# A change to a kernel

A Trainium2 kernel in Tile. Each change is traced through the code before it is run; then its result is given, and at the end why.

## The inputs

From the reference program:

~~~python
D_MODEL = 2048
BATCH = 1
SEQ = 256
DEPTH = 1
DEC_BATCH = 8
DEC_SEQ = 8
PAST_LEN = 2048
PAGE_SIZE = 128
MIX_WIDTH = D_MODEL
GDN_HEADS = 8
GDN_DK = 128
GDN_DV = 128
RET_HEADS = 4
RET_DK = 256
RET_DV = 256
CONV_WIDTH = 4
CHUNK = 64
N_MEM = 256
MEM_HEADS = 4
MEM_HEAD_DIM = D_MODEL // MEM_HEADS
D_FF = -(-8 * D_MODEL // (3 * 256)) * 256
EPS = 1e-6
ROPE_BASE = 10000.0
GDN_QK = GDN_HEADS * GDN_DK
GDN_V = GDN_HEADS * GDN_DV
GDN_CONV_DIM = 2 * GDN_QK + GDN_V
RET_QK = RET_HEADS * RET_DK
RET_V = RET_HEADS * RET_DV
IN_WIDTH = GDN_CONV_DIM + GDN_V + 2 * GDN_HEADS + 2 * RET_QK + 2 * RET_V
kernel_name = "hybrid_gdn_retention_memory_step"
_drawn_inputs = setup_inputs
def setup_inputs(seed: int = 0) -> dict:
    key = jax.random.key(seed)
    ks = jax.random.split(key, 32)
    f32 = jnp.float32
    nrm = lambda k, shape, s: jax.random.normal(k, shape, f32) * s
    gain = lambda k, shape: 1.0 + 0.02 * jax.random.normal(k, shape, f32)
    L = DEPTH
    return {
        "x_prompt": nrm(ks[0], (BATCH, SEQ, D_MODEL), 1.0),
        "x_sample": nrm(ks[1], (DEC_BATCH, DEC_SEQ, D_MODEL), 1.0),
        "mem_prompt": nrm(ks[2], (BATCH, N_MEM, D_MODEL), 1.0),
        "cache_mem_k": nrm(ks[3], (L, DEC_BATCH, N_MEM, MEM_HEADS, MEM_HEAD_DIM), 1.0),
        "cache_mem_v": nrm(ks[4], (L, DEC_BATCH, N_MEM, MEM_HEADS, MEM_HEAD_DIM), 1.0),
        "state_gdn": nrm(ks[5], (L, DEC_BATCH, GDN_HEADS, GDN_DK, GDN_DV), 0.1),
        "state_gdn_conv": nrm(ks[6], (L, DEC_BATCH, CONV_WIDTH - 1, GDN_CONV_DIM), 1.0),
        "state_ret": nrm(ks[7], (L, DEC_BATCH, RET_HEADS, RET_DK, RET_DV), 0.1),
        "norm_mix": gain(ks[8], (L, D_MODEL)),
        "w_in": nrm(ks[9], (L, D_MODEL, IN_WIDTH), D_MODEL ** -0.5),
        "conv_w": nrm(ks[10], (L, GDN_CONV_DIM, CONV_WIDTH), CONV_WIDTH ** -0.5),
        "gdn_a_log": jnp.log(jax.random.uniform(ks[11], (L, GDN_HEADS), f32, 1.0, 16.0)),
        "gdn_dt_bias": nrm(ks[12], (L, GDN_HEADS), 0.1),
        "gdn_norm": gain(ks[13], (L, GDN_DV)),
        "ret_norm": gain(ks[14], (L, RET_V)),
        "w_out": nrm(ks[15], (L, MIX_WIDTH, D_MODEL), MIX_WIDTH ** -0.5),
        "norm_mem_in": gain(ks[16], (L, D_MODEL)),
        "norm_cross": gain(ks[17], (L, D_MODEL)),
        "w_mem_q": nrm(ks[18], (L, D_MODEL, MEM_HEADS * MEM_HEAD_DIM), D_MODEL ** -0.5),
        "w_mem_k": nrm(ks[19], (L, D_MODEL, MEM_HEADS * MEM_HEAD_DIM), D_MODEL ** -0.5),
        "w_mem_v": nrm(ks[20], (L, D_MODEL, MEM_HEADS * MEM_HEAD_DIM), D_MODEL ** -0.5),
        "w_mem_o": nrm(ks[21], (L, MEM_HEADS * MEM_HEAD_DIM, D_MODEL), (MEM_HEADS * MEM_HEAD_DIM) ** -0.5),
        "norm_ffn": gain(ks[22], (L, D_MODEL)),
        "w_gate": nrm(ks[23], (L, D_MODEL, D_FF), D_MODEL ** -0.5),
        "w_up": nrm(ks[24], (L, D_MODEL, D_FF), D_MODEL ** -0.5),
        "w_down": nrm(ks[25], (L, D_FF, D_MODEL), D_FF ** -0.5),
        "norm_final": gain(ks[26], (D_MODEL,)),
    }
def setup_inputs(seed=0):
    import zlib
    import numpy as np
    out = dict(_drawn_inputs(seed))
    spreads = {}
    factors = {'gdn_dt_bias': 3.935,
     'gdn_norm': 7.904,
     'ret_norm': 6.828,
     'norm_mem_in': 2.909,
     'norm_cross': 8.0,
     'norm_ffn': 4.269,
     'norm_final': 2.894}
    for name, (base, spread) in spreads.items():
        noise = np.random.default_rng([zlib.crc32(name.encode()), seed]).standard_normal(out[name].shape)
        drawn = base * np.exp(spread * noise) if base else spread * noise
        out[name] = __import__('jax').numpy.asarray(drawn.astype(out[name].dtype))
    for name, factor in factors.items():
        out[name] = (out[name] * factor).astype(out[name].dtype)
    return out
~~~

## The kernel

This version passes the check below. Parts that the changes do not touch are left out, as marked.

~~~python
from contextlib import ExitStack
import concourse.bass as bass
import concourse.tile as tile
from concourse import mybir
from concourse.masks import make_identity
from concourse._compat import with_exitstack
F32 = mybir.dt.float32
F32R = mybir.dt.float32r
AF = mybir.ActivationFunctionType
ALU = mybir.AluOpType
AX = mybir.AxisListType
P = 128
D = 2048
KT = D // P
NP = 256
NB = 8
NL = 8
NS = NB * NL
NT = NP + NS
GH = 8
RH = 4
RD = 256
MH = 4
MD = 512
NM = 256
DFF = 5632
EPS = 1e-6
CW = 347
CO = 344
CZ = 3 * GH * P
_C = {}
_NC = 0
# ... lines 33 to 36 left out
RT = 3 * P + NS + 2 * NS
def _constants():
    import numpy as np
    c = np.zeros((P, _NC), np.float32)
    def put(name, a):
        a = np.asarray(a, np.float64)
        lo, hi = _C[name]
        c[: a.shape[0], lo:hi] = a.reshape(a.shape[0], -1)
    i = np.arange(P)
    row, col = i[:, None], i[None, :]
    same = row // NL == col // NL
# ... lines 48 to 63 left out
    put("blkq", (row % 32) // NL == np.arange(4)[None, :])
    half = RD // 2
    lin = np.arange(half, dtype=np.float32) * np.float32(1.0 / (half - 1))
    inv = (10000.0 ** (-lin.astype(np.float64))).astype(np.float32)
    pos = np.concatenate([np.arange(NP), np.tile(np.arange(NL) + 2048, NB)]).astype(np.float32)
    ang = (inv[:, None] * pos[None, :]).astype(np.float32).astype(np.float64)
    trig = np.concatenate([np.cos(ang), np.sin(ang)], 1).astype(np.float32)
    lg = np.log1p(-np.exp2(-5.0 - np.arange(RH)))
    kd = np.zeros((P, RH, 3))
    for h in range(RH):
        kd[:, h, 0] = np.exp(lg[h] * (255 - i)) / 16
        kd[:, h, 1] = np.exp(lg[h] * (127 - i)) / 16
        kd[:, h, 2] = np.exp(lg[h] * (7 - i % NL)) / 16
    put("kdec", kd)
    put("pexp", np.tile([-0.5] * 5 + [0.5] * 5, (P, 1)))
    put("fold", (row % 32) == np.arange(16)[None, :])
    t = np.zeros((RH, P, RT), np.float32)
    r6, c6, same6 = row[:NS], col[:, :NS], same[:NS, :NS]
    for h in range(RH):
        d = np.where(row <= col, np.exp(lg[h] * np.maximum(col - row, 0)), 0) / 16
        o = np.exp(lg[h] * (col + P - row)) / 16
        t[h, :, :P], t[h, :, P : 2 * P], t[h, :, 2 * P : 3 * P] = d, o, d
        t[h, :NS, 3 * P : 3 * P + NS] = np.where(same6 & (r6 <= c6), np.exp(lg[h] * np.maximum(c6 - r6, 0)), 0) / 16
        for quad in range(2):
            for j in range(4):
                for l in range(NL):
                    t[h, 40 * j + l, 3 * P + NS + quad * NS + 32 * quad + NL * j + l] = np.exp(lg[h] * (l + 1))
    return {"consts": c, "trig": trig, "rtab": t}, [float(np.exp(lg[h] * NL)) for h in range(RH)]
@with_exitstack
def tile_hybrid_step(ctx: ExitStack, tc: tile.TileContext, I, O, gamma8):
    nc = tc.nc
    act, dve, pool, pe = nc.scalar, nc.vector, nc.gpsimd, nc.tensor
    bc = lambda ap, shape: ap.to_broadcast(shape)
    def opened(name, bufs=1, side="left"):
        st = ExitStack()
        return st, st.enter_context(tc.tile_pool(name=name, bufs=bufs, side=side, reuse_waits="tile"))
    const = ctx.enter_context(tc.tile_pool(name="const", bufs=1))
    wp = ctx.enter_context(tc.tile_pool(name="wp", bufs=3))
    sm = ctx.enter_context(tc.tile_pool(name="sm", bufs=2))
    pmm = ctx.enter_context(tc.tile_pool(name="pmm", bufs=4, space=bass.MemoryType.PSUM))
    psm = ctx.enter_context(tc.tile_pool(name="psm", bufs=4, space=bass.MemoryType.PSUM))
    def ps():
        return psm.tile([P, 512], F32, tag="ps", name="ps")
    def mm():
        return pmm.tile([P, 512], F32, tag="mm", name="mm")
    def units():
        return ((0, 0, P), (1, P, P), (2, NP, NS))
    class Weights:
        AHEAD, CUT = 4, 1
        def __init__(self):
            self.specs, self.raw, self.cutd, self.pos = [], [], [], 0
        def add(self, src, kk, cols):
            self.specs.append((src, kk, cols))
        def load(self, upto):
            while len(self.raw) < min(upto, len(self.specs)):
                src, kk, cols = self.specs[len(self.raw)]
                t = wp.tile([P, 1024], F32, tag="raw", name="raw", bufs=4)
                nc.sync.dma_start(t[:, : kk * cols], src)
                self.raw.append(t)
        def cut(self, upto):
            while len(self.cutd) < min(upto, len(self.specs)):
                i = len(self.cutd)
                self.load(i + 1)
                _, kk, cols = self.specs[i]
                n, raw = kk * cols, self.raw[i]
                hi = wp.tile([P, 1024], F32R, tag="hi", name="hi")
                lo = wp.tile([P, 1024], F32R, tag="lo", name="lo")
                act.copy(hi[:, :n], raw[:, :n])
                dve.tensor_tensor(lo[:, :n], raw[:, :n], hi[:, :n].bitcast(F32), ALU.subtract)
                self.cutd.append((hi, lo))
                self.raw[i] = None
        def next(self):
            i = self.pos
            self.pos += 1
            self.cut(i + 1 + self.CUT)
            self.load(i + 1 + self.AHEAD)
            r, self.cutd[i] = self.cutd[i], None
            return r
    W = Weights()
    class Bulk:
        def __init__(self):
            self.parts, self.last = [], None
        def add(self, name, gen):
            self.parts.append((name, gen))
        def step(self):
            if not self.parts:
                return None
            try:
                ns, ins = next(self.parts[0][1])
            except StopIteration:
                self.parts.pop(0)
                return 0.0
            self.last = ins.ins
            return ns
        def draw(self, ns):
            while ns > 0:
                d = self.step()
                if d is None:
                    return
                ns -= d
        def until(self, name):
            while any(n == name for n, _ in self.parts):
                self.step()
    B = Bulk()
    def weave(small, per):
        while True:
            if B.last is None:
                w = next(small, -1)
            else:
                with tc.issue_after(B.last):
                    w = next(small, -1)
            if w == -1:
                return
            B.draw(per * (w or 1))
    def project(name, srcs, xs, evac, n=NT, kt=KT, banks=None, held=None):
        for k0 in range(0, kt, 4):
            for src in srcs:
                kk = min(4, kt - k0)
                W.add(src[:, k0 * 2 * P : (k0 + kk) * 2 * P], kk, 2 * P)
        def run():
            x = xs()
            pss = [[(banks or mm)() for _ in range(2)] for _ in srcs]
            for k0 in range(0, kt, 4):
                for s in range(len(srcs)):
                    hi, lo = W.next()
                    for m in range(2):
                        o = pss[s][m][:, :n]
                        for k in range(min(4, kt - k0)):
                            w = slice((2 * k + m) * P, (2 * k + m + 1) * P)
                            g = k0 + k
                            xh, xl = x[g]
                            pe.matmul(o, hi[:, w], xh[:, :n], start=g == 0, stop=False)
                            pe.matmul(o, hi[:, w], xl[:, :n], start=False, stop=False)
                            yield 3 * n / 2.4, pe.matmul(o, lo[:, w], xh[:, :n], start=False, stop=g == kt - 1)
            for s in range(len(srcs)):
                for m in range(2):
                    if held is None or held[0]:
                        evac(s, m, pss[s][m])
                    else:
                        held[1].append((evac, s, m, pss[s][m]))
        B.add(name, run())
    def split(src, to, n=NT, scale=None, dst=None):
        hi, lo = dst or (to.tile([P, n], F32R, tag="act", name="act") for _ in range(2))
        if scale is None:
            act.copy(hi[:, :n], src)
            dve.tensor_tensor(lo[:, :n], src, hi[:, :n].bitcast(F32), ALU.subtract)
        else:
            act.activation(hi[:, :n], src, AF.Copy, scale=scale)
            dve.scalar_tensor_tensor(lo[:, :n], src, scale, hi[:, :n].bitcast(F32), op0=ALU.mult, op1=ALU.subtract)
        return hi, lo
    ident = const.tile([P, P], F32, name="ident")
    make_identity(nc, ident)
    ones = const.tile([P, P], F32, name="ones")
    dve.memset(ones, 1.0)
    mhalf = const.tile([P, 8], F32, name="mhalf")
    pool.memset(mhalf, -0.5)
    gT = const.tile([P, 96], F32, name="gT")
    acts = ctx.enter_context(tc.tile_pool(name="acts", bufs=2 * KT))
    zg_st, zg = opened("zg", GH + 2)
    mc_st, mc = opened("mc", 1, "right")
    cst = mc.tile([P, _NC], F32, name="cst")
    trig = mc.tile([P, 2 * NT], F32, name="trig")
    cosR, sinR = trig[:, :NT], trig[:, NT:]
    def cc(name):
        lo, hi = _C[name]
        return cst[:, lo:hi]
    cw = mc.tile([P, 4, 24], F32, name="cw")
    cvT = mc.tile([P, 24, 24], F32, name="cvT")
    cvN = mc.tile([P, 24, 27], F32, name="cvN")
    rB = mc.tile([P, NT], F32, name="rB")
    HP = GH // 2
    beta = mc.tile([P, HP, 5], F32, name="beta")
    g5 = mc.tile([P, HP, 5], F32, name="g5")
    eG = mc.tile([P, HP, 5], F32, name="eG")
    nG = mc.tile([P, HP, 5], F32, name="nG")
    eS = mc.tile([P, HP, 5], F32, name="eS")
    eT = mc.tile([P, HP, 5], F32, name="eT")
    eTC = mc.tile([P, HP, 2 * NB], F32, name="eTC")
    def rstd_of(accs, width, n=NT):
        pt = ps()
        for u, o, w in units():
            if o < n:
                for i, acc in enumerate(accs):
                    pe.matmul(pt[:w, u : u + 1], acc[:, o : o + w], ones[:, 0:1], start=i == 0, stop=i == len(accs) - 1)
        r = sm.tile([P, 3], F32, tag="rstd", name="rstd")
        pool.memset(r, 1.0)
        dve.tensor_scalar(r[:, 0:2], pt[:, 0:2], 1.0 / width, EPS, op0=ALU.mult, op1=ALU.add)
        if n > NP:
            dve.tensor_scalar(r[:NS, 2:3], pt[:NS, 2:3], 1.0 / width, EPS, op0=ALU.mult, op1=ALU.add)
        rr = sm.tile([P, 3], F32, tag="rstd2", name="rstd2")
        pool.tensor_tensor(rr, r, mhalf[:, :3], ALU.pow)
        return rr
    def spread(rr, n=NT):
        pt = ps()
        for u, o, w in units():
            if o < n:
                pe.matmul(pt[:, o : o + w], bc(rr[:w, u : u + 1], [w, P]), ident[:w, :w], start=True, stop=True)
        return pt[:, :n]
    xs1 = []
    post, szs = {}, {}
    gst = {}
    held = [False, []]
    for hp in range(HP):
        for kind in range(3):
            def evac(s, m, pm, kind=kind, hp=hp):
                gp = gst["pool"]
                if m == 0:
                    post[hp, kind] = gp.tile([P, 5 * P], F32, tag="post", name="post", bufs=6)
                po = post[hp, kind]
                ch = kind * GH + 2 * hp + m
                pre = gp.tile([P, CW], F32, tag="pre", name="pre", bufs=2)
                pool.memset(pre[:, 0:3], 0.0)
                smp = pre[:, 259:347].rearrange("p (b x) -> p b x", x=11)
                pool.tensor_copy(smp[:, :, 0:3], cvT[:, ch, :].rearrange("p (b r) -> p b r", r=3))
                dve.tensor_tensor(pre[:, 3:259], pm[:, :NP], rB[:, :NP], ALU.mult)
                dve.tensor_tensor(smp[:, :, 3:11], pm[:, NP:NT].rearrange("p (b l) -> p b l", l=NL), rB[:, NP:NT].rearrange("p (b l) -> p b l", l=NL), ALU.mult)
                cy = gp.tile([P, CW], F32, tag="cy", name="cy", bufs=2)
                act.activation(cy[:, :CO], pre[:, 0:CO], AF.Copy, scale=cw[:, 0, ch : ch + 1])
                for i in range(1, 4):
                    dve.scalar_tensor_tensor(cy[:, :CO], pre[:, i : i + CO], cw[:, i, ch : ch + 1], cy[:, :CO], op0=ALU.mult, op1=ALU.add)
                act.activation(po[:, m * NP : (m + 1) * NP], cy[:, :NP], AF.Silu)
                cys = cy[:, 259:347].rearrange("p (b x) -> p b x", x=11)[:, :, 0:NL]
                act.activation(po[:, 512 + m * NS : 512 + (m + 1) * NS].rearrange("p (b l) -> p b l", l=NL), cys, AF.Silu)
                pool.tensor_copy(cvN[:, ch, 0:3], pre[:, 256:259])
                pool.tensor_copy(cvN[:, ch, 3:27].rearrange("p (b r) -> p b r", r=3), smp[:, :, 8:11])
            project(f"P{hp}", [I["w_in"][kind * HP + hp]], lambda: xs1, evac, held=held if hp == 0 and kind < 2 else None)
        def evacz(s, m, pm, hp=hp):
            z = zg.tile([P, NT], F32, tag="z", name="z")
            dve.tensor_tensor(z, pm[:, :NT], rB, ALU.mult)
            act.activation(z, z, AF.Silu)
            szs[2 * hp + m] = z
        project(f"P{hp}", [I["w_in"][3 * HP + hp]], lambda: xs1, evacz)
    rtil = {}
    rst = {}
    for h in range(RH):
        src = lambda kind: I["w_in"][16 + kind * RH + h]
        def rot(nm, h=h):
            eo = []
            def evac(s, m, pm):
                rp = rst["proj"]
                if nm == "q" and m == 0:
                    rtil[h, "rt"] = rp.tile([P, RT], F32, tag="rt", name="rt")
                    nc.sync.dma_start(rtil[h, "rt"], I["rtab"][h])
                eo.append(pm)
                if m == 0:
                    return
                e, o = eo[0][:, :NT], eo[1][:, :NT]
                res = []
                for (a, b, op) in ((e, o, ALU.subtract), (o, e, ALU.add)):
                    x = rp.tile([P, NT], F32, tag=nm + str(len(res)), name="rx")
                    y = rp.tile([P, NT], F32, tag="ry", name="ry", bufs=1)
                    dve.tensor_tensor(x, a, cosR, ALU.mult)
                    dve.tensor_tensor(y, b, sinR, ALU.mult)
                    pool.tensor_tensor(x, x, y, op)
                    res.append(x)
                rtil[h, nm] = res
            return evac
        def scaled(nm, silu, h=h):
            rtil[h, nm] = []
            def evac(s, m, pm):
                x = rst["g"].tile([P, NT], F32, tag="z", name="z") if silu else rst["proj"].tile([P, NT], F32, tag=nm + str(m), name="rv")
                dve.tensor_tensor(x, pm[:, :NT], rB, ALU.mult)
                if silu:
                    act.activation(x, x, AF.Silu)
                rtil[h, nm].append(x)
            return evac
        project(f"R{h}", [src(0)], lambda: xs1, rot("q"))
        project(f"R{h}", [src(1)], lambda: xs1, rot("k"))
        project(f"R{h}", [src(2)], lambda: xs1, scaled("v", False))
        project(f"R{h}", [src(3)], lambda: xs1, scaled("g", True))
    with tc.tile_pool(name="prep", bufs=1, side="right") as pp:
        xT = pp.tile([P, KT, NT], F32, name="xT")
        nc.sync.dma_start(gT, I["gains"])
        for q in range(4):
            for f in (4 * q, 4 * q + 2):
                nc.sync.dma_start(xT[:, f : f + 2], I["x"][:, f : f + 2])
                if f % 4 == 0:
                    W.load(q + 1)
        wba = pp.tile([P, KT, 32], F32, name="wba")
        al5 = pp.tile([P, 2, HP, 5], F32, name="al5")
        nc.sync.dma_start(wba, I["w_ba"])
        nc.sync.dma_start(cst, I["consts"])
        nc.sync.dma_start(al5, I["gates"])
        nc.sync.dma_start(cw, I["conv_w"])
        nc.sync.dma_start(cvT, I["conv_state"])
        nc.sync.dma_start(trig, I["trig"])
        for f in range(KT):
            xs1.append(split(xT[:, f, :], acts, scale=gT[:, f : f + 1]))
            if f % 4 == 1 and f < 12:
                W.cut(f // 4 + 1)
        def prep():
            acc = pp.tile([P, NT], F32, name="acc0")
            for f in range(KT):
                o = pp.tile([P, NT], F32, tag="sq0", name="sq0", bufs=8) if f else acc
                act.activation(o, xT[:, f, :], AF.Square)
                if f:
                    pool.tensor_tensor(acc, acc, o, ALU.add)
                if f % 4 == 3:
                    yield 2
            wbg = pp.tile([P, KT, 32], F32, name="wbg")
            dve.tensor_tensor(wbg, wba, bc(gT[:, :KT].unsqueeze(2), [P, KT, 32]), ALU.mult)
            rr = rstd_of([acc], D)
            yield
            act.copy(rB, spread(rr))
            yield
            dve.tensor_tensor(trig.rearrange("p (a t) -> p a t", a=2), trig.rearrange("p (a t) -> p a t", a=2), bc(rB.unsqueeze(1), [P, 2, NT]), ALU.mult)
            pt = ps()
            for kk in range(4):
                for j in range(4):
                    k = 4 * kk + j
                    pe.matmul(pt[32 * j : 32 * j + 32, :NT], wbg[:, k, :], xT[:, k, :], start=kk == 0, stop=kk == 3)
            pb = pp.tile([P, NT + NS], F32, name="pb")
            dve.tensor_tensor(pb[:, :NT], pt[:, :NT], rB, ALU.mult)
            dve.tensor_copy(pb[:, NT:], pb[:, NP:NT])
            yield
            pt = ps()
            for u in range(3):
                pe.matmul(pt[:, u * 16 : u * 16 + 16], pb[:, u * P : u * P + P], cc("fold"), start=True, stop=True)
            ba = pp.tile([P, 2, HP, 5], F32, name="ba")
            for u in range(2):
                dve.tensor_copy(ba[:, :, :, u:4:2], pt[:, u * 16 : u * 16 + 16].rearrange("p (s a h) -> p s a h", s=2, a=HP))
            for h in range(2):
                r = slice(h * NS, (h + 1) * NS)
                dve.tensor_copy(ba[r, :, :, 4], pt[r, 32:48].rearrange("p (s a h) -> p s a h", s=2, a=HP)[:, :, :, h])
            act.activation(al5[:, 0], al5[:, 0], AF.Exp)
            act.activation(beta, ba[:, 0], AF.Exp, scale=-1.0)
            dve.tensor_scalar(beta, beta, 1.0, None, op0=ALU.add)
            dve.reciprocal(beta, beta)
            av = pp.tile([P, HP, 5], F32, name="av")
            dve.tensor_tensor(av, ba[:, 1], al5[:, 1], ALU.add)
            ab = pp.tile([P, HP, 5], F32, name="ab")
            dve.scalar_tensor_tensor(ab, av, -1.0, av, op0=ALU.mult, op1=ALU.max)
            act.activation(ab, ab, AF.Exp, scale=-1.0)
            dve.tensor_scalar(ab, ab, 1.0, None, op0=ALU.add)
            act.activation(ab, ab, AF.Ln)
            dve.scalar_tensor_tensor(ab, av, 0.0, ab, op0=ALU.max, op1=ALU.add)
            dve.scalar_tensor_tensor(g5, ab, -1.0, al5[:, 0], op0=ALU.mult, op1=ALU.mult)
            gb = pp.tile([P, HP, 2 * NB], F32, name="gb")
            dve.tensor_tensor(gb, bc(g5[:, :, 4:5], [P, HP, 2 * NB]), bc(cc("blk").unsqueeze(1), [P, HP, 2 * NB]), ALU.mult)
            yield 3
            pt = ps()
            n = HP * 5
            gf = g5.rearrange("p a u -> p (a u)")
            for i, name in enumerate(("triI", "triIC", "strict", "strictC")):
                pe.matmul(pt[:, i * n : (i + 1) * n], cc(name), gf, start=True, stop=True)
            pe.matmul(pt[:, 4 * n : 5 * n], ones, gf, start=True, stop=True)
            pe.matmul(pt[:, 5 * n : 5 * n + 64], ones, gb.rearrange("p a b -> p (a b)"), start=True, stop=True)
            pv = lambda i: pt[:, i * n : (i + 1) * n].rearrange("p (a u) -> p a u", u=5)
            for dst, i in ((eG, 0), (eS, 2)):
                act.activation(dst[:, :, 0:4], pv(i)[:, :, 0:4], AF.Exp)
                act.activation(dst[:, :, 4:5], pv(i + 1)[:, :, 4:5], AF.Exp)
            act.activation(eT, pv(4), AF.Exp)
            act.activation(eTC.rearrange("p a b -> p (a b)"), pt[:, 5 * n : 5 * n + 64], AF.Exp)
            dve.tensor_scalar(nG, eG, -1.0, None, op0=ALU.mult)
        weave(prep(), 1700.0)
    gdn_st, gp = opened("gdn", 1, "right")
    gst["pool"] = gp
    held[0] = True
    for evac, s, m, pm in held[1]:
        evac(s, m, pm)
    def gdn(hp):
        q, k, v = (post.pop((hp, kind)) for kind in range(3))
        un = lambda t, u: t[:, u * P : (u + 1) * P]
        g4 = lambda ap: ap.rearrange("p (u c) -> p u c", c=P)
        S0 = []
        for h in range(2):
            s = gp.tile([P, NB, P], F32, tag="S0", name="S0", bufs=3)
            nc.sync.dma_start(s, I["state_gdn"][2 * hp + h])
            S0.append(s)
        gin = gp.tile([P, 5, P], F32, tag="t5", name="gin", bufs=4)
        dve.tensor_tensor(gin[:, 0:4], bc(cc("triI").unsqueeze(1), [P, 4, P]), bc(g5[:, hp, 0:4].unsqueeze(2), [P, 4, P]), ALU.mult)
        dve.tensor_scalar(gin[:, 4], cc("triIC"), g5[:, hp, 4:5], None, op0=ALU.mult)
        t1, t2, t3, t4 = ps(), ps(), ps(), ps()
        for u in range(4):
            pe.transpose(un(t1, u), un(k, u), ident)
        for i, s in enumerate((k, v, q)):
            pe.transpose(un(t2, i), un(s, 4), ident)
        for u in range(4):
            pe.transpose(un(t3, u), un(v, u), ident)
        for u in range(4):
            pe.transpose(un(t4, u), un(q, u), ident)
        ssq = gp.tile([P, 10], F32, tag="ssq", name="ssq", bufs=2)
        jk = gp.tile([P, P], F32, tag="jk", name="jk", bufs=1)
        sq = lambda t, col: act.activation(jk, t, AF.Square, accum_out=ssq[:, col : col + 1])
        for u in range(4):
            sq(un(t1, u), 5 + u)
        sq(un(t2, 0), 9)
        s10 = gp.tile([P, 10], F32, tag="s10", name="s10", bufs=2)
        b2 = gp.tile([P, 5], F32, tag="b2", name="b2", bufs=2)
        dve.tensor_scalar(s10[:, 5:10], ssq[:, 5:10], EPS, None, op0=ALU.add)
        dve.reciprocal(b2, s10[:, 5:10])
        dve.tensor_tensor(b2, b2, beta[:, hp], ALU.mult)
        kd = gp.tile([P, 5, P], F32, tag="kd", name="kd")
        for u in range(4):
            act.activation(kd[:, u], un(t1, u), AF.Copy, scale=eS[:, hp, u : u + 1])
        act.activation(kd[:, 4], un(t2, 0), AF.Copy, scale=eS[:, hp, 4:5])
        sq(un(t2, 2), 4)
        for u in range(4):
            sq(un(t4, u), u)
        dve.tensor_scalar(s10[:, 0:5], ssq[:, 0:5], 128.0, 128.0 * EPS, op0=ALU.mult, op1=ALU.add)
        r10 = gp.tile([P, 10], F32, tag="r10", name="r10", bufs=2)
        pool.tensor_tensor(r10, s10, cc("pexp"), ALU.pow)
        vr = gp.tile([P, 5, P], F32, tag="vr", name="vr")
        dve.tensor_tensor(vr[:, 0:4], g4(t3), bc(r10[:, 5:9].unsqueeze(2), [P, 4, P]), ALU.mult)
        dve.tensor_scalar(vr[:, 4], un(t2, 1), r10[:, 9:10], None, op0=ALU.mult)
        yield 1.5
        pD, pC = ps(), ps()
        pe.matmul(pD, cc("strict"), gin[:, 0:4].rearrange("p u c -> p (u c)"), start=True, stop=True)
        pe.matmul(un(pC, 0), cc("strictC"), gin[:, 4], start=True, stop=True)
        DT = gp.tile([P, 5, P], F32, tag="t5", name="DT", bufs=4)
        act.activation(DT[:, 0:4], g4(pD), AF.Exp)
        act.activation(DT[:, 4], un(pC, 0), AF.Exp)
        DM = gp.tile([P, 5, P], F32, tag="t5", name="DM", bufs=4)
        pool.tensor_tensor(DM[:, 0:4], DT[:, 0:4], bc(cc("triI").unsqueeze(1), [P, 4, P]), ALU.mult)
        pool.tensor_tensor(DM[:, 4], DT[:, 4], cc("triIC"), ALU.mult)
        kq = gp.tile([P, 2, 4, 2, 16], F32, tag="kq", name="kq")
        for h in range(2):
            for i, t in enumerate((k, q)):
                pool.tensor_copy(kq[:, h, :, i, :].rearrange("p j (b l) -> p j b l", b=2), t[:, 512 + h * NS : 512 + (h + 1) * NS].rearrange("p (j b l) -> p j b l", b=2, l=NL))
        yield
        pK, pQ, pC = ps(), ps(), ps()
        for u in range(4):
            pe.matmul(un(pK, u), un(k, u), un(k, u), start=True, stop=True)
        pe.matmul(un(pC, 0), un(k, 4), un(k, 4), start=True, stop=True)
        for u in range(4):
            pe.matmul(un(pQ, u), un(k, u), un(q, u), start=True, stop=True)
        pe.matmul(un(pC, 1), un(k, 4), un(q, 4), start=True, stop=True)
        pR = ps()
        for h in range(2):
            for j in range(4):
                pe.matmul(pR[32 * j : 32 * j + 32, h * NP : (h + 1) * NP], kq[:, h, j].rearrange("p i t -> p (i t)"), S0[h][:, 2 * j : 2 * j + 2, :], start=True, stop=True)
        Nt = gp.tile([P, 5, P], F32, tag="t5", name="Nt", bufs=4)
        for u in range(4):
            dve.scalar_tensor_tensor(Nt[:, u], un(pK, u), b2[:, u : u + 1], DT[:, u], op0=ALU.mult, op1=ALU.mult)
        dve.scalar_tensor_tensor(Nt[:, 4], un(pC, 0), b2[:, 4:5], DT[:, 4], op0=ALU.mult, op1=ALU.mult)
        R = gp.tile([P, 2, 2, P], F32, tag="R", name="R")
        act.copy(R.rearrange("p h a v -> p (h a v)"), pR)
        Nm = gp.tile([P, 5, P], F32, tag="t5", name="Nm", bufs=4)
        dve.tensor_tensor(Nm, Nt, bc(cc("m8").unsqueeze(1), [P, 5, P]), ALU.mult)
        Nc = gp.tile([P, 5, NL], F32, tag="Nc", name="Nc")
        dve.tensor_reduce(Nc, Nm.rearrange("p u (b c) -> p u c b", c=NL), op=ALU.add, axis=AX.X)
        Z = gp.tile([P, 5, NL, NL], F32, tag="Z", name="Z")
        d8 = cc("d8").rearrange("p (m c) -> p m c", c=NL)
        dve.tensor_tensor(Z, bc(Nc.unsqueeze(2), [P, 5, NL, NL]), bc(d8.unsqueeze(1), [P, 5, NL, NL]), ALU.mult)
        yield 1.5
        pB = ps()
        pe.matmul(pB[:, :NT], cc("b8"), Z.rearrange("p u m c -> p (u m c)"), start=True, stop=True)
        pS = ps()
        for o, name in ((0, "selK"), (1, "selQ")):
            for h in range(2):
                for par in range(2):
                    pe.matmul(pS[h * NS : (h + 1) * NS, o * P : (o + 1) * P], cc(name)[:, par * NS : (par + 1) * NS], R[:, h, par], start=par == 0, stop=par == 1)
        NB8 = pB[:, :NT].rearrange("p (u m c) -> p u m c", m=NL, c=NL)
        U8 = gp.tile([P, 5, NL], F32, tag="U8", name="U8")
        tmp = gp.tile([P, 5, NL], F32, tag="tmp8", name="tmp8")
        dve.tensor_copy(U8, bc(d8[:, :, 0].unsqueeze(1), [P, 5, NL]))
        for m in range(NL - 1):
            n = NL - 1 - m
            dve.tensor_tensor(tmp[:, :, :n], NB8[:, :, m, m + 1 :], bc(U8[:, :, m : m + 1], [P, 5, n]), ALU.mult)
            dve.tensor_tensor(U8[:, :, m + 1 :], U8[:, :, m + 1 :], tmp[:, :, :n], ALU.subtract)
        U = gp.tile([P, 5, P], F32, tag="U", name="U", bufs=2)
        dve.tensor_tensor(U.rearrange("p u (b c) -> p u b c", c=NL), bc(U8.unsqueeze(2), [P, 5, 16, NL]), bc(cc("b8").rearrange("p (b c) -> p b c", c=NL).unsqueeze(1), [P, 5, 16, NL]), ALU.mult)
        lv = lambda i: cc("lvl")[:, i * P : (i + 1) * P]
        Ns = []
        for i in range(3):
            t = gp.tile([P, 4, P], F32, tag="Ns", name="Ns", bufs=3)
            pool.tensor_tensor(t, Nt[:, 0:4], bc(lv(i).unsqueeze(1), [P, 4, P]), ALU.mult)
            Ns.append(t)
        qkd = gp.tile([P, 5, P], F32, tag="qkd", name="qkd")
        dve.tensor_tensor(qkd[:, 0:4], g4(pQ), DM[:, 0:4], ALU.mult)
        dve.tensor_tensor(qkd[:, 4], un(pC, 1), DM[:, 4], ALU.mult)
        rh = gp.tile([P, 2, P], F32, tag="rh", name="rh")
        rhC = gp.tile([P, P], F32, tag="rhC", name="rhC")
        dve.scalar_tensor_tensor(rhC, un(pS, 0), nG[:, hp, 4:5], vr[:, 4], op0=ALU.mult, op1=ALU.add)
        qSC = gp.tile([P, P], F32, tag="qSC", name="qSC")
        act.activation(qSC, un(pS, 1), AF.Copy, scale=eG[:, hp, 4:5])
        yield 1.5
        w = gp.tile([P, 5, P], F32, tag="w", name="w")
        oR = gp.tile([P, 5, P], F32, tag="oR", name="oR")
        pX, pY = ps(), ps()
        for u in range(4):
            pe.transpose(un(pX, u), U[:, u], ident)
        pe.matmul(un(pY, 0), U[:, 4], rhC, start=True, stop=True)
        X = gp.tile([P, 4, P], F32, tag="X", name="X", bufs=2)
        act.copy(X, g4(pX))
        act.activation(w[:, 4], un(pY, 0), AF.Copy, scale=b2[:, 4:5])
        yield
        for i in range(3):
            pQ = ps()
            for u in range(4):
                pe.matmul(un(pQ, u), Ns[i][:, u], X[:, u], start=True, stop=True)
            Q = gp.tile([P, 4, P], F32, tag="Q", name="Q")
            act.copy(Q, g4(pQ))
            if i == 0:
                pO = ps()
                pe.matmul(un(pO, 0), qkd[:, 4], w[:, 4], start=True, stop=True)
                dve.tensor_tensor(oR[:, 4], un(pO, 0), qSC, ALU.add)
                for h in range(2):
                    pool.tensor_tensor(S0[h], S0[h], bc(eTC[:, hp, h * NB : (h + 1) * NB].unsqueeze(2), [P, NB, P]), ALU.mult)
                wm = gp.tile([P, NB, P], F32, tag="wm", name="wm")
                for h in range(2):
                    r = slice(h * NS, (h + 1) * NS)
                    pool.tensor_tensor(wm[r], bc(w[r, 4].unsqueeze(1), [NS, NB, P]), bc(cc("blk")[r, h * NB : (h + 1) * NB].unsqueeze(2), [NS, NB, P]), ALU.mult)
            yield
            pX, pU = ps(), ps()
            for u in range(4):
                pe.matmul(un(pX, u), U[:, u], Q[:, u], start=True, stop=True)
            for u in range(4):
                pe.matmul(un(pU, u), Q[:, u], U[:, u], start=True, stop=True)
            Xn = gp.tile([P, 4, P], F32, tag="X", name="X", bufs=2)
            Un = gp.tile([P, 5, P], F32, tag="U", name="U", bufs=2)
            dve.tensor_tensor(Xn, X, g4(pX), ALU.subtract)
            dve.tensor_tensor(Un[:, 0:4], U[:, 0:4], g4(pU), ALU.subtract)
            X, U = Xn, Un
# ... lines 578 to 590 left out
        Q = gp.tile([P, 4, NS], F32, tag="Q", name="Q6")
# ... lines 592 to 609 left out
        S1 = gp.tile([P, 2, P], F32, tag="S1", name="S1")
# ... lines 611 to 618 left out
        qS = gp.tile([P, 2, P], F32, tag="qS", name="qS")
# ... lines 620 to 639 left out
        S2 = gp.tile([P, 2, P], F32, tag="S2", name="S2")
# ... lines 641 to 644 left out
        so = gp.tile([P, 5], F32, tag="so", name="so", bufs=2)
        for u in range(5):
            act.activation(jk, oR[:, u], AF.Square, accum_out=so[:, u : u + 1])
        f1 = gp.tile([P, 5], F32, tag="f1", name="f1", bufs=2)
        dve.tensor_tensor(f1, r10[:, 0:5], r10[:, 0:5], ALU.mult)
        dve.tensor_tensor(f1, f1, so, ALU.mult)
        dve.tensor_scalar(f1, f1, 1.0 / P, EPS, op0=ALU.mult, op1=ALU.add)
        pool.tensor_tensor(f1, f1, mhalf[:, :5], ALU.pow)
        dve.tensor_tensor(f1, f1, r10[:, 0:5], ALU.mult)
        dve.tensor_tensor(oR, oR, bc(f1.unsqueeze(2), [P, 5, P]), ALU.mult)
# ... lines 655 to 663 left out
    def ret(h):
        rp = rst["pool"]
        q, k, v, g, rt = (rtil.pop((h, n)) for n in ("q", "k", "v", "g", "rt"))
        kdec = lambda u: cc("kdec")[:, 3 * h + u : 3 * h + u + 1]
        Ss = []
        for quad in range(2):
            s = rp.tile([P, 4, 2, RD], F32, tag="rS", name="rS", bufs=2)
            nc.sync.dma_start(s, I["state_ret"][h, quad])
            Ss.append(s)
        kv4 = rp.tile([P, 2, 4, P], F32, tag="kv4", name="kv4")
# ... lines 674 to 684 left out
        vN = rp.tile([P, 2, RD], F32, tag="vN", name="vN")
        vC = rp.tile([NS, RD], F32, tag="vC", name="vC")
# ... lines 687 to 693 left out
        kN = rp.tile([P, 2, RD], F32, tag="kN", name="kN")
# ... lines 695 to 697 left out
        for quad in range(2):
# ... lines 699 to 701 left out
            a = rp.tile([P, RD], F32R, tag="ka", name="ka", bufs=2)
            b = rp.tile([P, RD], F32R, tag="vb", name="vb", bufs=2)
# ... lines 704 to 709 left out
            for bp in range(2):
                x = rp.tile([P, 2, RD], F32R, tag="vm", name="vm", bufs=2)
                pool.tensor_tensor(x, bc(b.bitcast(F32).unsqueeze(1), [P, 2, RD]), bc(cc("blkq")[:, 2 * bp : 2 * bp + 2].unsqueeze(2), [P, 2, RD]), ALU.mult)
                vm[quad, bp] = x
        yield
# ... lines 715 to 726 left out
        pT = rp.tile([P, 3 * P], F32, tag="pT", name="pT")
        pTC = rp.tile([NS, NS], F32, tag="pTC", name="pTC")
        dve.tensor_tensor(pT, psc[:, : 3 * P], rt[:, : 3 * P], ALU.mult)
        dve.tensor_tensor(pTC, pscC[:NS, :NS], rt[:NS, 3 * P : 3 * P + NS], ALU.mult)
        Rt = rp.tile([P, 2, RD], F32, tag="Rt", name="Rt")
        act.copy(Rt.rearrange("p a v -> p (a v)"), pR)
        yield
        def states(quad, bp):
            for e in range(2):
                pS = ps()
                pe.matmul(pS, ka[quad][:, e * P : (e + 1) * P], vm[quad, bp].rearrange("p b v -> p (b v)"), start=True, stop=True)
                sv = Ss[quad][:, 2 * bp : 2 * bp + 2, e, :]
                dve.scalar_tensor_tensor(sv, sv, gamma8[h], pS.rearrange("p (b v) -> p b v", b=2), op0=ALU.mult, op1=ALU.add)
            if bp == 1:
                nc.sync.dma_start(O["state_ret_sample"][h, quad], Ss[quad])
# ... lines 742 to 747 left out
        Sn = rp.tile([P, 2 * RD], F32, tag="Sn", name="Sn")
# ... lines 749 to 760 left out
        so = rp.tile([P, 3], F32, tag="rso", name="rso")
        pool.memset(so, 1.0)
        jk = rp.tile([P, RD], F32, tag="rjk", name="rjk")
        for u in range(2):
# ... lines 765 to 767 left out
        f1 = rp.tile([P, 3], F32, tag="rf1", name="rf1")
        pool.tensor_tensor(f1, so, mhalf[:, :3], ALU.pow)
        oN = rp.tile([P, 3, RD], F32, tag="oN", name="oN")
        for u in range(2):
# ... lines 772 to 785 left out
    class SumSq:
        def __init__(self, apart=KT):
            self.accs, self.n, self.apart = [], 0, apart
        def add(self, x):
            nrm = rs["nrm"]
            if self.n == 0 or self.n >= self.apart:
                acc = nrm.tile([P, NT], F32, tag=f"acc{min(self.n, 1)}", name="acc")
                act.activation(acc, x, AF.Square)
                self.accs.append(acc)
            else:
                sq = nrm.tile([P, NT], F32, tag="sq", name="sq")
                act.activation(sq, x, AF.Square)
                pool.tensor_tensor(self.accs[0], self.accs[0], sq, ALU.add)
            self.n += 1
        def rstd(self, width):
            return rstd_of(self.accs, width)
    def residual(name, w, xs, ssq, xg, gain, firsts=2):
        def evac_at(f0):
            def evac(s, m, pm):
                f = f0 + 2 * s + m
                xT = rs["x"]
                dve.tensor_tensor(xT[:, f, :], xT[:, f, :], pm[:, :NT], ALU.add)
                if ssq is not None:
                    ssq.add(xT[:, f, :])
                if xg is not None:
                    xg.append(split(xT[:, f, :], rs[name], scale=gT[:, gain + f : gain + f + 1]))
            return evac
# ... lines 813 to 820 left out
        def evac(s, m, pm, g=g):
            dve.tensor_tensor(rs["qo"][:, 2 * g + m, :], pm[:, :NT], rs["rB"], ALU.mult)
        project("Q", [I["w_mem_q"][g]], lambda: xg2, evac)
    memT, kTs, vNs = [], {}, {}
    def mem_kv(h):
        for g in range(2):
            def evac(s, m, pm, g=g):
                if g == 0 and m == 0:
                    kTs[h] = rs["att"].tile([P, 4, NM], F32, tag="kT", name="kT")
                dve.tensor_tensor(kTs[h][:, 2 * g + m, :], pm[:, :NM], rs["mrB"], ALU.mult)
# ... lines 831 to 833 left out
        def values():
# ... lines 835 to 846 left out
            vNs[h] = rs["att"].tile([P, 2, MD], F32, tag="mvN", name="mvN")
# ... lines 848 to 858 left out
    for part, nh in enumerate((16, 14, 14)):
        hid[part] = []
        for t in range(f0, f0 + nh, 2):
            def evac(s, m, pm, sg={}, part=part):
                fp = rs["ffn"]
                if s == 0:
                    a = fp.tile([P, NT], F32, tag="ga", name="ga", bufs=3)
                    dve.tensor_tensor(a, pm[:, :NT], rs["rB"], ALU.mult)
                    act.activation(a, a, AF.Silu)
                    sg[m] = a
                    return
                u = fp.tile([P, NT], F32, tag="up", name="up", bufs=2)
                dve.tensor_tensor(u, pm[:, :NT], rs["rB"], ALU.mult)
                pool.tensor_tensor(u, u, sg[m], ALU.mult)
                hid[part].append(split(u, rs["hid"]))
            turn[0] += 1
            project("F", [I["w_gate"][t // 2], I["w_up"][t // 2]], lambda: xg3, evac, banks=(ps, mm)[turn[0] % 2])
        for g in range(KT // 2):
            def evac(s, m, pm, g=g, part=part):
                f = 2 * g + m
                x = rs["x"][:, f, :]
                dve.tensor_tensor(x, x, pm[:, :NT], ALU.add)
                if part == 2:
                    sq3.add(x)
                    dve.tensor_scalar(x, x, gT[:, 64 + f : 65 + f], None, op0=ALU.mult)
            project("F", [I["w_down"][g][:, f0 * 2 * P : (f0 + nh) * 2 * P]], lambda part=part: hid[part], evac, kt=nh)
        f0 += nh
    rpA_st, rpA = opened("rpA")
    rst["proj"], rst["g"] = rpA, zg
    B.until("P0")
    for hp in range(HP - 1):
        weave(gdn(hp), 2400.0)
        B.until(f"P{hp + 1}")
    weave(gdn(HP - 1), 2400.0)
    nc.sync.dma_start(O["state_gdn_conv"], cvN)
    B.until("R0")
    gdn_st.close()
    zh_st, rst["g"] = opened("zh", GH - 2)
    rpB_st, rpB = opened("rpB", 1, "right")
    ret_st, rst["pool"] = opened("ret", 1, "right")
    zs = list(szs[h] for h in range(GH))
    for h in range(RH - 1):
        rst["proj"] = (rpB, rpA)[h % 2]
        weave(ret(h), 5000.0)
        B.until(f"R{h + 1}")
    for f in range(KT - 2):
        mix[f] = split(zs[f], acts)
    weave(ret(RH - 1), 1900.0)
    for f in range(KT - 2, KT):
        mix[f] = split(zs[f], acts)
# ... lines 909 to 914 left out
    res = ctx.enter_context(tc.tile_pool(name="res", bufs=1, side="right", reuse_waits="tile"))
    rs["nrm"] = nrm = ctx.enter_context(tc.tile_pool(name="nrm", bufs=2, side="right", reuse_waits="tile"))
    xT = rs["x"] = res.tile([P, KT, NT], F32, name="xR")
    nc.sync.dma_start(xT, I["x"])
    rs["rB"] = rB = res.tile([P, NT], F32, name="rB2")
    xg2_st, rs["W"] = opened("xg2", 2 * KT, "right")
    B.until("W")
    def norm(ssq):
        yield
        rr = ssq.rstd(D)
        yield
        act.copy(rB, spread(rr))
    qo_st, qop = opened("qo")
    qo = rs["qo"] = qop.tile([P, KT, NT], F32, name="qo")
    mrB = rs["mrB"] = qop.tile([P, NM], F32, name="mrB")
    mr = rs["mr"] = qop.tile([P, 3], F32, name="mr")
    mp_st, mp = opened("memp", 1, "right")
    weave(norm(sq1), 2500.0)
    def mem_prep():
        mT = mp.tile([P, KT, NM], F32, name="mT")
        for q in range(4):
            nc.sync.dma_start(mT[:, 4 * q : 4 * q + 4], I["mem"][:, 4 * q : 4 * q + 4])
        acc = mp.tile([P, NM], F32, name="macc")
        yield
        for f in range(KT):
            memT.append(split(mT[:, f, :], acts, n=NM, scale=gT[:, 16 + f : 17 + f], dst=[acts.tile([P, NT], F32R, tag="act", name="act") for _ in range(2)]))
            sq = mp.tile([P, NM], F32, tag="msq", name="msq", bufs=2) if f else acc
            act.activation(sq, mT[:, f, :], AF.Square)
            if f:
                pool.tensor_tensor(acc, acc, sq, ALU.add)
            yield
        dve.tensor_copy(mr, rstd_of([acc], D, NM))
        yield
        act.copy(mrB, spread(mr, NM))
    weave(mem_prep(), 5200.0)
    B.until("Q")
    mp_st.close()
# ... lines 952 to 955 left out
    def softmax(pS, nb):
        mx = ap.tile([P, 2], F32, tag="mx", name="mx")
        dve.tensor_reduce(mx[:, :nb], pS, op=ALU.max, axis=AX.X)
        dve.tensor_scalar(mx[:, :nb], mx[:, :nb], -sc, None, op0=ALU.mult)
        p = ap.tile([P, 2, NM], F32, tag="p", name="p")
        sx = ap.tile([P, 2], F32, tag="sx", name="sx")
        for b in range(nb):
            act.activation(p[:, b, :], pS[:, b, :], AF.Exp, bias=mx[:, b : b + 1], scale=sc, accum_out=sx[:, b : b + 1])
        dve.reciprocal(sx[:, :nb], sx[:, :nb])
        for b in range(nb):
            dve.tensor_scalar(p[:, b, :], p[:, b, :], sx[:, b : b + 1], None, op0=ALU.mult)
        return p
    def attend_sample(h):
        pS = ps()
        for quad in range(2):
            t0 = NP + 32 * quad
            for db in range(4):
                Kt = ap.tile([P, 4, NM], F32, tag="Kt", name="Kt", bufs=4)
# ... lines 974 to 984 left out
        pT = ap.tile([P, 4, P], F32, tag="spT", name="spT")
# ... lines 986 to 988 left out
        for quad in range(2):
            pO = ps()
            for dh in range(2):
                for mt in range(2):
                    V = ap.tile([P, 4, NM], F32, tag="Vs", name="Vs", bufs=4)
# ... lines 994 to 996 left out
            o = ap.tile([P, MD], F32, tag="so", name="so")
# ... lines 998 to 1010 left out
    def attend_prompt(h):
# ... lines 1012 to 1022 left out
        pT = ap.tile([P, 2, NP], F32, tag="pT", name="apT")
# ... lines 1024 to 1033 left out
    def attend(h):
        if h > 0:
            yield from attend_prompt(h - 1)
        yield from attend_sample(h)
    for h in range(MH):
        weave(attend(h), 3400.0)
        B.until(f"V{h}")
    for f in range(KT - 4):
        xo[f] = split(qo[:, f, :], acts)
    weave(attend_prompt(MH - 1), 4000.0)
    for f in range(KT - 4, KT):
        xo[f] = split(qo[:, f, :], acts)
    att_st.close()
    rs["O"] = ctx.enter_context(tc.tile_pool(name="xg3", bufs=2 * KT, side="right", reuse_waits="tile"))
    B.until("O")
    qo_st.close()
    rs["ffn"] = ctx.enter_context(tc.tile_pool(name="ffn", bufs=2, reuse_waits="tile"))
    rs["hid"] = acts
    weave(norm(sq2), 3500.0)
    B.until("F")
    pt = spread(sq3.rstd(D))
# ... lines 1055 to 1060 left out
_OUTS = {
# ... lines 1062 to 1072 left out
    def cols(w, c=2 * P):
        k, n = w.shape
        return w.reshape(k // P, P, n // c, c).transpose(2, 1, 0, 3).reshape(n // c, P, k // P * c)
    def even_odd(w):
        k, n = w.shape
        return w.reshape(k, n // RD, RD // 2, 2).transpose(0, 1, 3, 2).reshape(k, n)
    def rows(x):
        return x.T.reshape(KT, P, -1).transpose(1, 0, 2)
# ... lines 1081 to 1136 left out
def kernel(**inputs):
# ... lines 1138 to 1143 left out
    arrays, I, O = {}, {}, {}
    laid = _layout_in({k: _np.asarray(v) for k, v in inputs.items()})
    for name, a in list(laid.items()) + list(tables.items()):
        a = _np.ascontiguousarray(a)
        arrays[f"in_{name}_dram"] = a
        I[name] = nc.dram_tensor(f"in_{name}_dram", a.shape, mybir.dt.from_np(a.dtype), kind="ExternalInput").ap()
    for name, shape in _OUTS.items():
        O[name] = nc.dram_tensor(f"out_{name}_dram", shape, F32, kind="ExternalOutput").ap()
# ... lines 1152 to 1156 left out
~~~

## The check

Each version is built for the chip and then run in the instruction-level simulator with its race detector on. The run must end, and the outputs must be finite and agree with the reference within bounds. A version can fail by a data race, a semaphore race, a deadlock, NaN or inf, wrong values, a read of memory that it has not written, or a refusal by the build. The simulator fills memory that was never written with NaN and refuses most reads of bytes that still belong to an earlier tile. Tile gives a tile its slot at its first write; tiles of one tag take their slots in the order in which the code first writes them, while other ready work may be reordered; a deadlock over slots is found when the kernel is built.

## Change 1, to the kernel above

~~~diff
--- before.py
+++ after.py
@@ -216,7 +216,7 @@
     ones = const.tile([P, P], F32, name="ones")
     dve.memset(ones, 1.0)
     mhalf = const.tile([P, 8], F32, name="mhalf")
-    pool.memset(mhalf, -0.5)
+    act.mul(mhalf, ones[:, :8], -0.5)
     gT = const.tile([P, 96], F32, name="gT")
     acts = ctx.enter_context(tc.tile_pool(name="acts", bufs=2 * KT))
     zg_st, zg = opened("zg", GH + 2)
@@ -415,7 +415,8 @@
             act.activation(eT, pv(4), AF.Exp)
             act.activation(eTC.rearrange("p a b -> p (a b)"), pt[:, 5 * n : 5 * n + 64], AF.Exp)
             dve.tensor_scalar(nG, eG, -1.0, None, op0=ALU.mult)
-        weave(prep(), 1700.0)
+        B.draw(3300.0)
+        weave(prep(), 1500.0)
     gdn_st, gp = opened("gdn", 1, "right")
     gst["pool"] = gp
     held[0] = True
~~~

### Trace

1. Hunk 1: `mhalf` (const, [P, 8]) is now written by `act.mul(mhalf, ones[:, :8], -0.5)` instead of a GpSimd memset. Hunk 2: `B.draw(3300.0)` is added before `weave(prep(), ...)`, and `per` falls from 1700 to 1500. It touches the order of the bulk matmuls, tag `mm` (4 banks), tags `raw`, `hi` and `lo`, and the `issue_after` anchors.

2. Is `mhalf` right? `dve.memset(ones, 1.0)` writes all of `ones` two lines earlier under that name, so each element becomes -0.5. Both operands are fp32 SBUF, which ScalarE reads and writes. Readers such as `pool.tensor_tensor(rr, r, mhalf[:, :3], ALU.pow)` are ordered by Tile's dependency tracking. Closed.

3. Are the early draw's operands ready? `xs1` is filled by the `for f in range(KT)` loop before the draw. The weights come through `W.next()`, which calls `cut` and `load` itself. Nine steps touch weight entries 0 and 1 only. `rB` is not read, because the first two evacuations are held. Closed.

4. What does one step cost? The yield is `3 * n / 2.4` with n = 320, so 400 ns. One project of P0 has 16 k-tiles times 2 m, or 32 steps. StopIteration returns 0.0 and costs nothing, so a draw goes straight on into the next project.

5. Count for the old code. `prep` yields 2 four times, then None three times, then 3. At 1700 the draws are 3400 (9 steps), 1700 (5 steps) and 5100 (13 steps): 36 + 15 + 13 = 64. That is exactly projects kind 0 and kind 1, and exactly four `mm` banks.

6. Count for the new code. The first draw, 3300, takes 9 steps. At 1500 the draws are 3000 (8 steps, four times), 1500 (4 steps, three times) and 4500 (12 steps): 9 + 32 + 12 + 12 = 65. Before the last draw, 53 steps have run. Its first 11 reach step 64, then project 1's StopIteration appends to `held[1]`, and step 65 enters kind 2.

7. What does step 65 do? `pss` asks for tiles 5 and 6 of tag `mm`, and the first matmul writes tile 5. The pool has `bufs=4`, and tiles 1 to 4 still sit in `held[1]`. Tile 5 needs one of their slots, each released only after its `evac(s, m, pm)` in the loop following `held[0] = True`. Does this alone block? That evacuation is VectorE work, and other ready work may be reordered ahead, so the late trace position alone is not a cycle.

8. What is anchored on step 65? `self.last = ins.ins` becomes that third matmul of kind 2. The remainder of `prep` runs under `tc.issue_after(B.last)`, so its PE instructions follow it: the four `cc(name)` matmuls, the `ones` by `gf` one, and `pe.matmul(pt[:, 5 * n : 5 * n + 64], ones, gb...)`. Thus the last reader of `gb`, a tile of pool `prep`, waits for the blocked matmul.

9. What does the releasing evacuation need? It reads `rB`, `cvT` and its `mm` tile, all ready earlier, since the `spread` matmul was anchored on an earlier step. It also writes `pre` in `gp`, opened on the right side after `prep` closed on that side. If that memory waits for `prep` as a whole, it waits for the `gb` matmul, and the cycle closes: evacuation, `gb` read, kind 2 matmul, an `mm` slot, evacuation. In the old count the anchor was step 64, which held a bank already, so no such edge existed.

10. Could the cycle open? `gdn` is opened with `reuse_waits="tile"`; if that limits the wait to overlapping tiles, `pre` would have to overlay `gb` (256 bytes, first written late in `prep`). The placement is not printed, and the Trainium skill does not say. This remains the one way out.

11. Other places: kind 2 does not finish before `gst["pool"]` exists, since it has run 1 of 32 steps. Weight entry 9's cut reuses slots of entry 6, whose readers precede step 65. No new bank conflict follows: tile 5 takes a bank only after its release.

12. Weighing: hunk 1 is harmless. Hunk 2 passes the four-bank limit by one step and anchors the end of `prep` on a matmul that waits for evacuations coming after `prep`. A deadlock over slots, met at the build, is the likelier outcome, with the per-tile reuse as the main doubt.

Verdict before the run: it deadlocks (chance of passing: 40 in 100).

### Result

The version deadlocked.

~~~text
DeadlockException: Deadlock detected!
Tile rstd_12521 (needed by I-12522, InstMemset from kernel.py::249) is waiting for a slot of tag 'rstd' (without tag= or offset=, a tile's tag is its name) of pool 'sm' (bufs=2); all of that tag's slots are held by rstd_7903, rstd_8919.
Tile rt_5371 (needed by I-5372, InstDMACopy from kernel.py::306) is waiting for a slot of tag 'rt' (without tag= or offset=, a tile's tag is its name) of pool 'rpA' (bufs=1); all of that tag's slots are held by rt_3891.
Tile mm_552 (needed by I-560, InstMatmult from kernel.py::195) is waiting for a slot of tag 'mm' (without tag= or offset=, a tile's tag is its name) of pool 'pmm' (bufs=4); all of that tag's slots are held by mm_207, mm_208, mm_356, mm_357.
Tile hi_693 (needed by I-695, InstTensorCopy from kernel.py::131) is waiting for a slot of tag 'hi' (without tag= or offset=, a tile's tag is its name) of pool 'wp' (bufs=3); all of that tag's slots are held by hi_522, hi_554, hi_663.
Tile raw_727 (needed by I-728, InstDMACopy from kernel.py::121) is waiting for a slot of tag 'raw' (without tag= or offset=, a tile's tag is its name) of pool 'wp' (bufs=4); all of that tag's slots are held by raw_526, raw_558, raw_667, raw_697.
If the tiles on a line above must be live at the same time, raise bufs= for their tag or give some of them another tag.
  line 1153, in kernel: with _tile.TileContext(nc) as tc:
~~~

## Trying a fix

Steps 6 to 9 found it: mm_552, needed by matmul I-560, is the fifth mm tile, opened by step 65, while mm_207, mm_208, mm_356 and mm_357 hold all four slots. This repair stops the draws before held[0] at 64 steps, trimming the added draw by one.

~~~diff
--- before.py
+++ after.py
@@ -416,5 +416,5 @@
             act.activation(eTC.rearrange("p a b -> p (a b)"), pt[:, 5 * n : 5 * n + 64], AF.Exp)
             dve.tensor_scalar(nG, eG, -1.0, None, op0=ALU.mult)
-        B.draw(3300.0)
+        B.draw(3000.0)
         weave(prep(), 1500.0)
     gdn_st, gp = opened("gdn", 1, "right")
~~~

At 400 ns a step, 3000 draws 8 steps instead of 9, and the total is 8 + 32 + 12 + 12 = 64, as in the passing kernel. Kind 2 then opens its mm tiles only after held[0] is True and the held evacuations are written. The early draw uses weight entry 0 alone, whose cut exists. The remaining risk is the changed interleaving of prep, which adds no new slot demand on ps, raw, hi or lo. Chance of passing: 92 in 100.

The patched version passed the check.

The run confirms that 64 steps before the held evacuations build and pass; it does not show which space closed the cycle, and the patched version was not run on a chip. The patch cures the fault and gives up one of the nine early steps. "at 64 steps" is a ceiling: fewer would also stay within four `mm` tiles. The `mhalf` hunk was tested only together with the draw.

## Why change 1 failed

The fault, from `bufs=4`, `held[1]` and the message: step 65 needs a fifth `mm` tile before the held evacuations are traced. By the code, its matmul is then the anchor of `tc.issue_after(B.last)` for the rest of `prep`, and the cycle closes if the evacuation that frees a slot waits for that anchored work. Before the change, `per` at 1700 with no early draw ended on exactly the last step of the second project. Nothing in `draw` enforces that limit. That the space of `pre` waits for `gb` remains likely; the message does not print that link.

On a chip. The build stops while the instructions are being ordered, so no program exists and nothing reaches a chip.

The trace in hindsight. Steps 6 to 8 decided it, and the runs bear them out: 65 steps deadlocked, and the patched version with 64 passed.

Step 3 has a slip: "Nine steps touch weight entries 0 and 1 only". The matmuls read those two entries, but the two `W.next()` calls also load entries 4 and 5 through `self.load(i + 1 + self.AHEAD)`. The verdict does not depend on it.

Steps 9 and 10 rested on an unprinted placement of `pre` against `gb`. The deadlock shows that the doubt in step 10 did not save the version; it does not print which space blocked the evacuations. No second fault showed.

To carry over. When a change retunes how much background matmul work is drawn during a phase whose evacuations are deferred, recount the steps with rounding up at each draw, and check whether the total opens an accumulation tile beyond the PSUM slots before those evacuations. Where it does, check that no evacuation which must free a slot waits, directly or through reused space, for code anchored on the step that needs the slot.
